# A change to a kernel

A Trainium2 kernel in raw Bass. Each change is traced through the code before it is run; then its result is given, and at the end why.

## The inputs

From the reference program:

~~~python
D_MODEL = 1024
BATCH = 1
SEQ = 256
DEPTH = 2
N_A = DEPTH // 2
N_B = DEPTH - N_A
M_HEADS = 4
M_DQK = 128
M_DV = D_MODEL // M_HEADS
M_CHUNK = 64
M_SPLITS = [M_HEADS * M_DQK, 2 * M_HEADS * M_DQK, 2 * M_HEADS * M_DQK + M_HEADS * M_DV,
            2 * M_HEADS * M_DQK + 2 * M_HEADS * M_DV, 2 * M_HEADS * M_DQK + 2 * M_HEADS * M_DV + M_HEADS]
M_IN = 2 * M_HEADS * M_DQK + 2 * M_HEADS * M_DV + 2 * M_HEADS
A_HEADS = 8
A_DH = D_MODEL // A_HEADS
ROT_DIM = A_DH // 4
ROPE_THETA = 500000.0
MOBA_BLOCK = 256
MOBA_TOPK = 3
Q_BLOCK = 128
D_FF = 2816
CONV_W = 3
EPS = 1e-6
D_CONV = 512
CONV_WIDTH = 31
N_HEADS = 8
D_HEAD_OUT = 64
D_ATTN = N_HEADS * D_HEAD_OUT
D_MIX = D_CONV + D_ATTN
Q_LORA = 256
KV_LORA = 128
N_IDX_HEADS = 8
D_IDX = 64
TOPK_MAX = 256
N_BUCKETS = 32
MAX_DISTANCE = 128
SPLIT_SIZES = (D_CONV, D_CONV, D_CONV, Q_LORA, KV_LORA, D_IDX, N_IDX_HEADS, D_ATTN)
D_IN_PROJ = sum(SPLIT_SIZES)
_drawn_inputs = setup_inputs
def setup_inputs(seed=0):
    out = dict(first_inputs(seed))
    for name, value in second_inputs(seed + 1).items():
        if name != "x":
            out[name + "_2"] = value
    return out
def setup_inputs(seed=0):
    import zlib
    import numpy as np
    out = dict(_drawn_inputs(seed))
    spreads = {}
    factors = {'kv_norm': 3.752,
     'k_norm': 4.663,
     'b_norm': 5.331,
     'b_q_norm': 4.8,
     'f_conv_b': 2.697,
     'conv_b_2': 3.037,
     'conv_ln_b_2': 4.277,
     'conv_ln_g_2': 2.87,
     'q_norm_g_2': 3.891,
     'kv_norm_g_2': 4.371,
     'g_post_2': 2.717}
    for name, (base, spread) in spreads.items():
        noise = np.random.default_rng([zlib.crc32(name.encode()), seed]).standard_normal(out[name].shape)
        drawn = base * np.exp(spread * noise) if base else spread * noise
        out[name] = __import__('jax').numpy.asarray(drawn.astype(out[name].dtype))
    for name, factor in factors.items():
        out[name] = (out[name] * factor).astype(out[name].dtype)
    return out
~~~

## The kernel

This version passes the check below. Parts that the changes do not touch are left out, as marked.

~~~python
from contextlib import ExitStack
import numpy as np
import concourse.bass as bass
from concourse import mybir
F32 = mybir.dt.float32
ALU = mybir.AluOpType
ACT = mybir.ActivationFunctionType
AX = mybir.AxisListType
P = 128
T = 256
TB = T // P
D = 1024
DC = D // P
EPS = 1e-6
M_HEADS, M_DQK, M_DV = 4, 128, 256
A_HEADS, A_DH = 8, 128
ROT = A_DH // 4
HALF = ROT // 2
D_FF = 2816
FF_STEPS = D_FF // 256
DEPTH = 2
D_CONV, TAPS = 512, 31
CC = D_CONV // P
IDX_HEADS, D_IDX = 8, 64
TOPK = 64
IDX_ORDER = ((0, 2), (1, 3), (4, 6), (5, 7), (0, 2, 4, 6), (1, 3, 5, 7))
BUCKETS, MAX_DISTANCE = 32, 128
NEG = -1e30
CAUSAL = -3.0e38
PICKED = -3.4e38
RING = 8
DIAG = P + T
COLS = {}
_n = 0
for _name, _rows in ([("f_conv_w0", 132), ("f_conv_b0", 44), ("f_conv_w1", 132), ("f_conv_b1", 44),
                      ("a_norm", 8), ("f_norm", 16), ("kv_norm", 8), ("b_norm", 8), ("a_h_norm", 8),
                      ("k_norm", 1), ("b_q_norm", 1), ("c_2", 8), ("b_ada_2", 48), ("g_pre_2", 16),
                      ("conv_w_2", 248), ("conv_b_2", 8), ("conv_ln_g_2", 8), ("conv_ln_b_2", 8),
                      ("q_norm_g_2", 4), ("kv_norm_g_2", 2), ("g_post_2", 16)]):
    COLS[_name] = (_n, _rows)
    _n += _rows
NCOL = -(-_n // P) * P
NTURN = NCOL // P
CONST = {}
_n = 0
for _name, _w in (("ident", P), ("flip", P), ("mask_st", T), ("mask_ts", DIAG), ("mask_top", DIAG),
                  ("cos", TB * HALF), ("sin", TB * HALF), ("head_col", 16), ("head_row", 4 * P),
                  ("bucket", 3 * P)):
    CONST[_name] = (_n, _w)
    _n += _w
NCONST = _n
def shape_constants():
    c = np.zeros((P, NCONST), np.float32)
    def put(name, a):
        c[:a.shape[0], CONST[name][0]:CONST[name][0] + a.shape[1]] = a
    p = np.arange(P)
    put("ident", np.eye(P, dtype=np.float32))
    put("flip", np.eye(P, dtype=np.float32)[::-1])
    later = np.where(p[None, :] < p[:, None], NEG, 0.0)
    put("mask_st", np.concatenate([later, np.zeros((P, P))], 1))
    ahead = p[None, :] > p[:, None]
    for name, v in (("mask_ts", NEG), ("mask_top", CAUSAL)):
        m = np.where(ahead, v, 0.0)
        put(name, np.concatenate([m, np.zeros((P, P)), m], 1))
    inv = np.float32(500000.0) ** (-np.arange(0, ROT, 2, dtype=np.float32) / np.float32(ROT))
    ang = np.arange(T, dtype=np.float32)[:, None] * inv.astype(np.float32)[None, :]
    for name, f in (("cos", np.cos), ("sin", np.sin)):
        t = f(ang).astype(np.float32).reshape(TB, P, HALF)
        put(name, t.transpose(1, 0, 2).reshape(P, TB * HALF))
    hc = np.zeros((P, 4, 4))
    hr = np.zeros((4, 4, P))
    for h in range(4):
        hc[:, h, h] = 1
        hr[h, h, :] = 1
    put("head_col", hc.reshape(P, 16))
    put("head_row", hr.reshape(4, 4 * P))
    dist = np.maximum(T - 1 - np.arange(3 * P), 0)
    exact = BUCKETS // 2
    near = np.maximum(dist, 1).astype(np.float32)
# ... lines 80 to 84 left out
def model(nc, I, out):
    with ExitStack() as ctx:
        def sb(name, shape):
            return ctx.enter_context(nc.sbuf_tensor(name, shape, F32))
        sems = {}
        def S(name):
            if name not in sems:
                sems[name] = ctx.enter_context(nc.semaphore(name))
            return sems[name]
# ... lines 94 to 110 left out
        pb = [ctx.enter_context(nc.psum_tensor(f"bank{i}", [P, 512], F32)) for i in range(8)]
        def W(a, b):
            return work[:, a:b]
        def pc(name, w, at=0):
            a = CONST[name][0] + at
            return consts[:, a:a + w]
        def col(name, i):
            return cols[:, bass.ds(COLS[name][0] + i, 1)]
        def three(ap, n):
            return ap.rearrange("p (a b) -> p a b", a=n)
# ... lines 121 to 133 left out
        scratch = nc.dram_tensor("bias_rows", (8, 3 * P), F32)
        pstage = three(W(0, NCOL), NTURN)
        a_xq = three(W(0, 2048), DC)
        a_qT = three(W(0, 2048), 8)
# ... lines 138 to 186 left out
        def cut(w, c, n=256):
            return w.rearrange("(k p) n -> p k n", p=P)[:, :, c:c + n]
        def slot(n):
            return ring[:, n % RING, :]
        def slot8(n):
            return slot(n).rearrange("p (k n) -> p k n", k=8)
        HQ = M_HEADS * M_DQK
        loads = [[(slot8(n), cut(I["a_w_in"][0], 256 * n))] for n in range(12)]
        loads += [[(slot8(n), cut(I["a_w_out"][0], 256 * (n - 12)))] for n in range(12, 16)]
        loads += [[(slot8(n), cut(I["w_kv"], 256 * (n - 16)))] for n in range(16, 20)]
        loads += [[(slot8(n), cut(I["b_w_q"][0], 256 * (n - 20)))] for n in range(20, 24)]
        loads += [[(slot8(n), cut(I["w_kv"], D + 256 * (n - 24)))] for n in range(24, 28)]
        loads += [[(slot8(n), cut(I["b_w_o"][0], 256 * (n - 28)))] for n in range(28, 32)]
        O_VAL, O_GATE, O_GC, O_CQ, O_KV, O_KI, O_WI, O_GA = 0, 512, 1024, 1536, 1792, 1920, 1984, 1992
        for l in range(DEPTH):
            n = 32 + 16 * l
            w = I["w_in_2"][l]
            loads.append([(slot8(n), cut(w, O_CQ))])
            s = slot8(n + 1)
            loads.append([(s[:, :, 0:192], cut(w, O_KV, 192)), (s[:, :, 192:256], cut(w, O_KI, 64))])
            for i, c in ((2, O_VAL), (3, O_GATE)):
                loads.append([(slot8(n + i), cut(w, c))])
            loads.append([(slot(n + 4).rearrange("p (k n) -> p k n", k=2),
                           I["w_uq_2"][l].rearrange("(k p) n -> p k n", p=P))])
            for i, c in enumerate((O_VAL + 256, O_GATE + 256, O_GC, O_GC + 256, O_GA, O_GA + 256)):
                loads.append([(slot8(n + 5 + i), cut(w, c))])
            loads.append([(slot(n + 11).rearrange("p (k n) -> p k n", k=CC),
                           I["w_pw2_2"][l].rearrange("(k p) n -> p k n", p=P))])
            loads += [[(slot8(n + 12 + i), cut(I["w_out_2"][l], 256 * i))] for i in range(4)]
        landed = [0] * RING
        ring_count = []
        for n, parts in enumerate(loads):
            landed[n % RING] += 16 * len(parts)
            ring_count.append(landed[n % RING])
        def arrived(eng, n):
            eng.wait_ge(S(f"ring{n % RING}"), ring_count[n])
        def product(eng, n):
            eng.wait_ge(S("product"), n + 1)
        param_total = [0]
        block = ctx.enter_context(nc.Block())
        @block.sync
        def _(sp):
            def load(n):
                if n >= RING:
                    product(sp, n - RING)
                for dst, src in loads[n]:
                    sp.dma_start(dst, src).then_inc(S(f"ring{n % RING}"), 16)
            def load_ffn(f, i, par, first):
                up = I["f_w_up"][f].rearrange("(k p) n -> p k n", p=P)
                down = I["f_w_down"][f].rearrange("(k p) n -> p k n", p=P)
                g = FF_STEPS * f + i
                if not first:
                    sp.wait_ge(S("up_done"), g - 1)
                for j, c in enumerate((i * 256, D_FF + i * 256)):
                    sp.dma_start(fring[:, par, j, :].rearrange("p (k n) -> p k n", k=8),
                                 up[:, :, bass.ds(c, 256)]).then_inc(S(f"f_up{par}"), 16)
                if not first:
                    sp.wait_ge(S("down_done"), g - 1)
                sp.dma_start(fring[:, par, 2, :].rearrange("p (k n) -> p k n", k=2),
                             down[:, bass.ds(2 * i, 2), :]).then_inc(S(f"f_down{par}"), 16)
            def load_ada(l, k):
                src = I["w_ada_2"][l].rearrange("(k p) n -> p k n", p=P)
                for half in range(2):
                    sp.wait_ge(S("ada_free"), 2 * (8 * l + k) + half + 1)
                    sp.dma_start(f_ada[:, half, :].unsqueeze(1),
                                 src[:, bass.ds(k, 1), 1536 * half:1536 * half + 1536])\
                        .then_inc(S(f"ada{half}"), 16)
            def ffn_loads(f):
                sp.wait_ge(S("up_done"), FF_STEPS * f + 1)
                with sp.Fori(0, 4) as j:
                    for s in range(2):
                        load_ada(f, 2 * j + s)
                        load_ffn(f, 2 * j + s + 2, (FF_STEPS * f + s) % 2, False)
                load_ffn(f, FF_STEPS - 1, (FF_STEPS * f + FF_STEPS - 1) % 2, False)
            for n in range(RING):
                load(n)
            load_ffn(0, 0, 0, True)
            load_ffn(0, 1, 1, True)
            for n in range(8, 24):
                load(n)
            ffn_loads(0)
            load_ffn(1, 0, 1, False)
            load_ffn(1, 1, 0, False)
            for n in range(24, 40):
                load(n)
            ffn_loads(1)
            sp.wait_ge(S("down_done"), 2 * FF_STEPS)
            sp.wait_ge(S("rows_out"), 16)
            sp.dma_start(skew, bass.AP(scratch, 0, [[1, P], [3 * P, 8], [1, T]])).then_inc(S("skew_in"), 16)
            for l in range(DEPTH):
                if l > 0:
                    sp.wait_ge(S("uv_done"), 2 * l)
                w = I["w_in_2"][l].rearrange("(k p) n -> p k n", p=P)
                sp.dma_start(w_widx, w[:, :, O_WI:O_WI + 8]).then_inc(S("small_in"), 16)
                sp.dma_start(w_qidx, I["w_qidx_2"][l].rearrange("(k p) n -> p k n", p=P))\
                    .then_inc(S("small_in"), 16)
                sp.dma_start(w_uv, I["w_uv_2"][l].rearrange("h p n -> p h n")).then_inc(S("small_in"), 16)
                for n in (range(40, 48) if l == 0 else range(48, 64)):
                    load(n)
            sp.wait_ge(S("y_cp"), 4)
            sp.dma_start(out[0].rearrange("(b p) n -> p b n", p=P), y_rows).then_inc(S("stored"), 16)
            sp.wait_ge(S("stored"), 16)
        @block.gpsimd
        def _(pool):
            nc.gpsimd.memset(ones[:, :], 1.0).then_inc(S("ones_set"), 1)
            nc.gpsimd.memset(m_gw[:, :, :], 0.0).then_inc(S("gw_zero"), 1)
            for l in range(DEPTH):
                for h in range(8):
                    n = 8 * l + h
                    pool.wait_ge(S("kmask_done"), l + 1)
                    if h == 0:
                        pool.wait_ge(S("bias_cp"), 8)
                    if n >= 2:
                        pool.wait_ge(S("sc_read"), 8 + n - 1)
                    nc.gpsimd.tensor_tensor(am[h % 2], biasT[:, h, :], kmask, ALU.add)\
                        .then_inc(S("am_done"), 1)
        @block.scalar
        def _(act):
            done = [0]
            def link(ins):
                done[0] = done[0] + 1
                ins.then_inc(S("act_step"), 1)
                return done[0]
            def after(n):
                act.wait_ge(S("act_step"), n)
            def root(nn, src, tmp, dst):
                act.wait_ge(S("ms_done"), nn + 1)
                if nn >= 1:
                    act.wait_ge(S("rstd_done"), nn)
                after(link(nc.scalar.activation(tmp, src, ACT.Ln)))
                nc.scalar.activation(dst, tmp, ACT.Exp, scale=-0.5).then_inc(S("guess_done"), 1)
            def squares(k):
                for half in range(2):
                    act.wait_ge(S("h_ready"), k + 1)
                    nc.scalar.activation(sq[:, 4 * half:4 * half + 4, :], hT[:, 4 * half:4 * half + 4, :],
                                         ACT.Square).then_inc(S("sq_done"), 1)
            act.dma_start(x_rows[:, 0, :], I["x"][0, 0:P, :]).then_inc(S("x_in"), 16)
            act.dma_start(x_rows[:, 1, :], I["x"][0, P:T, :]).then_inc(S("x_in"), 16)
            act.dma_start(consts[:, :], I["consts"]).then_inc(S("const_in"), 16)
            flat = {"f_conv_w0": I["f_conv_w"][0].rearrange("j (c p) -> j c p", p=P),
                    "f_conv_w1": I["f_conv_w"][1].rearrange("j (c p) -> j c p", p=P),
                    "f_conv_b0": I["f_conv_b"][0].rearrange("(c p) -> c p", p=P),
                    "f_conv_b1": I["f_conv_b"][1].rearrange("(c p) -> c p", p=P)}
            n_param = 0
            for name, (at, n) in COLS.items():
                src = I[name] if name in I else flat[name]
                if name in ("kv_norm", "k_norm"):
                    src = src.rearrange("(c p) -> c p", p=P)
                elif name in I and name != "conv_w_2":
                    src = src.rearrange("l (c p) -> (l c) p", p=P)
                elif name == "conv_w_2":
                    src = src.rearrange("l j (c p) -> (l j c) p", p=P)
                elif "conv_w" in name:
                    src = src.rearrange("j c p -> (j c) p")
                done_rows = 0
                while done_rows < n:
                    r = at + done_rows
                    m = min(n - done_rows, P - r % P)
                    act.dma_start(pstage[r % P:r % P + m, r // P, :], src[done_rows:done_rows + m, :])\
                        .then_inc(S("param_in"), 16)
                    n_param += 1
                    done_rows += m
            param_total[0] = 16 * n_param
            act.wait_ge(S("gw_zero"), 1)
            w = I["a_w_in"][0].rearrange("(k p) n -> p k n", p=P)
            act.dma_start(m_gw[:, :, 0:4], w[:, :, 3072:3076]).then_inc(S("gw_in"), 16)
            act.dma_start(m_gw[:, :, 32:36], w[:, :, 3076:3080]).then_inc(S("gw_in"), 16)
            act.dma_start(sml[0:4, 160:161], I["a_b_gates"][0, 0, :].unsqueeze(1)).then_inc(S("gb_in"), 16)
            act.dma_start(sml[32:36, 160:161], I["a_b_gates"][0, 1, :].unsqueeze(1)).then_inc(S("gb_in"), 16)
            act.dma_start(sml[0:BUCKETS, 161:169], I["rel_bias_2"]).then_inc(S("rb_in"), 16)
            act.dma_start(sml[:, 64:96], I["k_norm"][0:ROT].partition_broadcast(P)).then_inc(S("gbc_in"), 16)
            act.dma_start(sml[:, 96:128], I["b_q_norm"][0, 0:ROT].partition_broadcast(P)).then_inc(S("gbc_in"), 16)
            act.wait_ge(S("params_turned"), 2)
            nc.scalar.activation(cols[:, 0:512], pb[4][:, :], ACT.Copy).then_inc(S("cols_done"), 1)
            nc.scalar.activation(cols[:, 512:NCOL], pb[5][:, 0:NCOL - 512], ACT.Copy)\
                .then_inc(S("cols_done"), 1)
            squares(0)
            act.wait_ge(S("rowsT_done"), 1)
            nc.scalar.activation(work[0:8, 11904:12288], pb[6][0:8, 0:3 * P], ACT.Copy)\
                .then_inc(S("rows_done"), 1)
            act.wait_ge(S("rows_done"), 1)
            act.dma_start(scratch.ap(), work[0:8, 11904:12288]).then_inc(S("rows_out"), 16)
            root(0, ms[:, 0:T], lny[:, 0:T], rstd[:, 0:T])
            act.wait_ge(S("fabs_done"), 1)
            after(link(nc.scalar.activation(rows[32:36, 2, :], rows[32:36, 1, :], ACT.Exp, scale=-1.0)))
            nc.scalar.activation(rows[32:36, 3, :], rows[32:36, 2, :], ACT.Ln, bias=1.0)\
                .then_inc(S("fln_done"), 1)
            for s in range(4):
                product(act, 4 + s)
                if s == 0:
                    act.wait_ge(S("rcol_done"), 1)
                for b in range(TB):
                    nc.scalar.activation(m_v[:, b, 256 * s:256 * s + 256], pb[(6 + s) % 8][:, 256 * b:256 * b + 256],
                                         ACT.Copy, scale=rcol[:, b:b + 1]).then_inc(S("m_v_out"), 1)
            act.wait_ge(S("m_rows_done"), 1)
            nc.scalar.activation(rows[0:4, 3, :], rows[0:4, 2, :], ACT.Exp, scale=-1.0)\
                .then_inc(S("floor_done"), 1)
            def decay(h):
                act.wait_ge(S("m_tmp"), h + 1)
                if h == 0:
                    act.wait_ge(S("ccol_done"), 1)
                e = m_e[h % 2]
                nc.scalar.activation(e[:, 0:T], e[:, 0:T], ACT.Exp, bias=sml[:, h:h + 1])\
                    .then_inc(S("m_exp"), 1)
                nc.scalar.activation(e[:, T:DIAG], e[:, T:DIAG], ACT.Exp, bias=sml[:, 4 + h:5 + h])\
                    .then_inc(S("m_exp"), 1)
            def numer(h):
                act.wait_ge(S("m_num_done"), h + 1)
                bank = pb[h % 2][:, :].rearrange("p (a b) -> p a b", a=2)
                nc.scalar.activation(m_num[:, 2 * h:2 * h + 2, :], bank, ACT.Copy).then_inc(S("m_num_out"), 1)
                if h >= 2:
                    act.wait_ge(S("m_sqs"), h - 1)
                nc.scalar.activation(m_sqn[:, 2 * (h % 2):2 * (h % 2) + 2, :], bank, ACT.Square)\
                    .then_inc(S("m_num_out"), 1)
# ... lines 401 to 410 left out
            def ffn(f):
                def step(g, i, par):
                    act.wait_ge(S("u_ready"), g + 1)
                    act.wait_ge(S("act_ready"), g)
                    for v in range(2):
                        for c in range(2):
                            n = 22 * v + 2 * i + c
                            nc.scalar.activation(f_t[v][:, c, :], f_u[:, v, c, 0:T], ACT.Identity,
                                                 bias=col(f"f_conv_b{f}", n),
                                                 scale=col(f"f_conv_w{f}", n)).then_inc(S("tap0_done"), 1)
                    act.wait_ge(S("gate_conv"), g + 1)
                    nc.scalar.activation(f_sg.rearrange("p (a b) -> p a b", a=2), f_t[1], ACT.Silu)\
                        .then_inc(S("silu_done"), 1)
                g0 = FF_STEPS * f
                for i in (0, 1):
                    step(g0 + i, i, (g0 + i) % 2)
                with act.Fori(0, 4) as j:
                    for s in range(2):
                        i = 2 * j + s + 2
                        step(g0 + i, i, (g0 + s) % 2)
                step(g0 + FF_STEPS - 1, FF_STEPS - 1, (g0 + FF_STEPS - 1) % 2)
            squares(1)
            root(2, ms[:, 0:T], lny[:, 0:T], rstd[:, 0:T])
            nc.scalar.activation(cact[:, :], cols[:, COLS["c_2"][0]:COLS["c_2"][0] + 8], ACT.Silu)\
                .then_inc(S("cact_done"), 1)
            ffn(0)
# ... lines 437 to 439 left out
            def rows_out(s):
                product(act, 16 + s)
                dst = (a_kt, a_qt, a_v)[s // 4]
                for b in range(TB):
                    c = 256 * (s % 4)
                    nc.scalar.activation(dst[:, b, c:c + 256], pb[banks[s]][:, 256 * b:256 * b + 256],
                                         ACT.Copy, scale=rcol[:, b:b + 1]).then_inc(S("tok_out"), 1)
            def head_squares(i):
                act.wait_ge(S("tok_out"), 8 * (i + 1))
                if i == 0:
                    act.wait_ge(S("rows_out"), 16)
                if i == 1:
                    act.wait_ge(S("rot_done"), 1)
                src = (a_kt, a_qt)[i]
                nc.scalar.activation(a_sq, src.rearrange("p a b -> p (a b)"), ACT.Square)\
                    .then_inc(S("hsq_done"), 1)
                root(4 + i, sml[:, 0:16], sml[:, 16:32], sml[:, 32:48])
# ... lines 457 to 471 left out
            def attention(a, oT):
                for n in range(10):
                    if n < 8:
                        h = 8 * a + n
                        act.wait_ge(S("max_done"), h + 1)
                        for b, (x, y) in enumerate(((0, P), (P, DIAG))):
                            at = 136 + 2 * (n % 2) + b
                            nc.scalar.activation(p_sb[n % 2][:, x:y], sc_sb[n % 2][:, x:y], ACT.Exp,
                                                 bias=sml[:, at:at + 1], accum_out=sml[:, at + 4:at + 5])\
                                .then_inc(S("exp_done"), 1)
                    if 1 <= n < 9:
# ... lines 483 to 495 left out
            for m in range(2):
                act.wait_ge(S("bias_turned"), m + 1)
                for half in range(2):
                    src = three(pb[2 * m + half][:, :], 2)
                    dst = biasT[:, 4 * m + 2 * half:4 * m + 2 * half + 2, :]
                    nc.scalar.activation(dst[:, :, 0:P], src[:, :, P:T], ACT.Copy).then_inc(S("bias_cp"), 1)
                    nc.scalar.activation(dst[:, :, P:DIAG], src, ACT.Copy).then_inc(S("bias_cp"), 1)
            def layer(l):
                nn = 7 + 4 * l
# ... lines 505 to 548 left out
                for c in range(CC):
# ... lines 550 to 552 left out
                    nc.scalar.activation(b_y[:, c, :], b_a[:, c, 0:T], ACT.Identity,
                                         bias=col("conv_b_2", 4 * l + c),
                                         scale=col("conv_w_2", 124 * l + c)).then_inc(S("conv0_done"), 1)
                act.wait_ge(S("yn_done"), l + 1)
                nc.scalar.activation(sq[:, 0:4, :], b_yn, ACT.Square).then_inc(S("ynsq_done"), 1)
# ... lines 558 to 577 left out
        def _(pe):
            mm = nc.tensor.matmul
            def feat(n, bank, x, w=None, nk=DC, chunks=2, at=0, x_ready=None, last_of_slot=True):
                w = slot8(n) if w is None else w
                arrived(pe, n)
                for c in range(chunks):
                    for k in range(nk):
                        if c == 0 and x_ready is not None:
                            x_ready(k)
                        last = mm(bank[:, T * c:T * (c + 1)], w[:, k, at + P * c:at + P * (c + 1)], x[:, k, :],
                                  start=(k == 0), stop=(k == nk - 1))
                return last.then_inc(S("product"), 1) if last_of_slot else last
            def token(n, bank, x, x_ready=None):
                arrived(pe, n)
                for b in range(TB):
                    for k in range(DC):
                        if b == 0 and x_ready is not None:
                            x_ready(k)
                        last = mm(bank[:, T * b:T * (b + 1)], x[:, k, P * b:P * (b + 1)], slot8(n)[:, k, :],
                                  start=(k == 0), stop=(k == DC - 1))
                last.then_inc(S("product"), 1)
            def ss(n, bank, src=None):
                pe.wait_ge(S("sum_done"), n + 1)
                mm(bank, ones[:, 0:P], sq[:, 0, :] if src is None else src, start=True, stop=True)\
                    .then_inc(S("ss_done"), 1)
            def token_rstd(bank):
                for b in range(TB):
                    last = nc.tensor.transpose(bank[:, P * b:P * (b + 1)], rstd[:, P * b:P * (b + 1)], ident)
                last.then_inc(S("rcol_turned"), 1)
            def xg_ready(base):
                return lambda k: pe.wait_ge(S("xg_ready"), base + k + 1)
            pe.wait_ge(S("const_in"), 16)
            pe.wait_ge(S("x_in"), 32)
            for m in range(4):
                for c in range(2):
                    for b in range(TB):
                        last = nc.tensor.transpose(pb[m][:, T * c + P * b:T * c + P * b + P],
                                                   x_rows[:, b, P * (2 * m + c):P * (2 * m + c + 1)], ident)
                last.then_inc(S("x_turned"), 1)
            pe.wait_ge(S("param_in"), param_total[0])
            for bank, r0, r1 in ((pb[4], 0, 4), (pb[5], 4, NTURN)):
                for r in range(r0, r1):
                    last = nc.tensor.transpose(bank[:, P * (r - r0):P * (r - r0 + 1)], pstage[:, r, :], ident)
                last.then_inc(S("params_turned"), 1)
            pe.wait_ge(S("rb_in"), 16)
            mm(pb[6][0:8, 0:3 * P], sml[0:BUCKETS, 161:169], pc("bucket", 3 * P)[0:BUCKETS, :],
               start=True, stop=True).then_inc(S("rowsT_done"), 1)
            pe.wait_ge(S("ones_set"), 1)
            feat(0, pb[0], xg, x_ready=xg_ready(0))
            feat(1, pb[1], xg)
            pe.wait_ge(S("cols_done"), 2)
            ss(0, pb[5][:, 0:T])
            feat(2, pb[2], xg)
            feat(3, pb[3], xg)
            pe.wait_ge(S("gw_in"), 32)
            for k in range(DC):
                last = mm(pb[4][0:64, 0:T], m_gw[:, k, :], xg[:, k, :], start=(k == 0), stop=(k == DC - 1))
            last.then_inc(S("m_gate_proj"), 1)
            pe.wait_ge(S("rstd_done"), 1)
            token_rstd(pb[5])
            pe.wait_ge(S("rows_done"), 1)
            token(4, pb[6], xg)
            token(5, pb[7], xg)
            pe.wait_ge(S("m_q_out"), 2)
            token(6, pb[0], xg)
            token(7, pb[1], xg)
            pe.wait_ge(S("m_rows_done"), 1)
            pe.wait_ge(S("rcol_done"), 1)
            for b in range(TB):
                last = nc.tensor.transpose(pb[5][:, 4 * b:4 * b + 4], rows[0:4, 5, P * b:P * (b + 1)],
                                           pc("ident", 4)[0:4, :])
            last.then_inc(S("ccol_turned"), 1)
            head_row = pc("head_row", 4 * P)[0:4, :]
            def spread(h, row, sem):
                last = mm(pb[4 + h // 2][:, T * (h % 2):T * (h % 2 + 1)], head_row[:, P * h:P * (h + 1)], row,
                          start=True, stop=True)
                if h % 2:
                    last.then_inc(S(sem), 1)
# ... lines 656 to 660 left out
            def m_scores(h):
                if h == 0:
                    pe.wait_ge(S("m_k_out"), 2)
                if h >= 2:
                    pe.wait_ge(S("m_p"), h - 1)
                bank = pb[2 + h % 2]
                mm(bank[:, 0:T], m_k[:, h, 0:P], m_q[:, h, :], start=True, stop=True)
                mm(bank[:, T:DIAG], m_k[:, h, P:T], m_q[:, h, P:T], start=True, stop=True)\
                    .then_inc(S("m_scores"), 1)
            def m_square_sum(h):
                pe.wait_ge(S("m_sqs"), h + 1)
                mm(pb[6][0:4, T:2 * T], pc("head_col", 16)[:, 4 * h:4 * h + 4], m_sqn[:, 2 * (h % 2), :],
                   start=False, stop=(h == 3), skip_group_check=True).then_inc(S("m_sums"), 1)
            m_scores(0)
            m_scores(1)
            for h in range(M_HEADS):
# ... lines 677 to 683 left out
                sel = pc("head_col", 16)[:, 4 * h:4 * h + 4]
                mm(pb[6][0:4, 0:T], sel, pt[:, 0:T], start=(h == 0), stop=False, skip_group_check=True)
                mm(pb[6][0:4, P:T], sel, pt[:, T:DIAG], start=False, stop=(h == 3), skip_group_check=True)
                if h >= 2:
                    pe.wait_ge(S("m_num_out"), 2 * (h - 1))
                for c in range(2):
                    o = T * c
                    at = M_DV * h + P * c
                    mm(pb[h % 2][:, o:o + T], m_v[:, 0, at:at + P], pt[:, 0:T], start=True, stop=False)
                    last = mm(pb[h % 2][:, o + P:o + T], m_v[:, 1, at:at + P], pt[:, T:DIAG],
                              start=False, stop=True)
                last.then_inc(S("m_num_done"), 1)
                if h < 2:
# ... lines 697 to 707 left out
            def ffn(f, nth):
                g0 = FF_STEPS * f
                def up(g, par, turn, x_ready=None):
                    if x_ready is None:
                        pe.wait_ge(S("u_ready"), g - 1)
                    pe.wait_ge(S(f"f_up{par}"), 32 * turn)
                    for j in range(2):
                        w = fring[:, par, j, :].rearrange("p (k n) -> p k n", k=8)
                        for c in range(2):
                            for k in range(DC):
                                if x_ready is not None and j == 0 and c == 0:
                                    x_ready(k)
                                last = mm(pb[4 + 2 * par + j][:, T * c:T * (c + 1)], w[:, k, P * c:P * (c + 1)],
                                          xg[:, k, :], start=(k == 0), stop=(k == DC - 1))
                    last.then_inc(S("up_done"), 1)
                def down(g, par, turn, first=False, end=False):
                    pe.wait_ge(S(f"f_down{par}"), 16 * turn)
                    pe.wait_ge(S("act_ready"), g + 1)
                    w = fring[:, par, 2, :].rearrange("p (k n) -> p k n", k=2)
                    for k in range(2):
                        for m in range(DC):
                            last = mm(pb[m // 2][:, T * (m % 2):T * (m % 2 + 1)], w[:, k, P * m:P * (m + 1)],
                                      f_act[:, par, T * k:T * (k + 1)],
                                      start=(first and k == 0 and m % 2 == 0), stop=(end and k == 1),
                                      skip_group_check=True)
                    last.then_inc(S("down_done"), 1)
# ... lines 734 to 739 left out
                else:
                    pe.wait_ge(S("u_ready"), g0 - 0)
                    up(g0 + 1, 1 - p, (g0 + 1) // 2 + 1, x_ready=lambda k: None)
                down(g0, p, g0 // 2 + 1, first=True)
                with pe.Fori(0, 4) as j:
                    for s in range(2):
                        g = 2 * j + (g0 + s + 2)
                        up(g, (g0 + s) % 2, j + ((g0 + s) // 2 + 2))
                        down(g - 1, (g0 + s + 1) % 2, j + ((g0 + s - 1) // 2 + 2))
                g = g0 + FF_STEPS - 1
                up(g, g % 2, g // 2 + 1)
                down(g - 1, (g - 1) % 2, (g - 1) // 2 + 1)
# ... lines 752 to 762 left out
            def attention(a, q, k, v, between=None):
                for n in range(10):
# ... lines 765 to 781 left out
                    if n >= 2:
# ... lines 783 to 787 left out
                        bank = pb[4 + n % 2]
                        mm(bank[:, 0:T], v(0, n - 2), pt[:, 0:T], start=True, stop=False)
                        mm(bank[:, P:T], v(1, n - 2), pt[:, T:DIAG], start=False, stop=True)\
                            .then_inc(S("o_done"), 1)
            pe.wait_ge(S("mod_red"), 6)
# ... lines 793 to 802 left out
            for s, bank in ((7, 0), (8, 1), (9, 2), (10, 3), (11, 4)):
                pe.wait_ge(S("tok_out"), 2 * (s - 7 if s < 11 else 4) + 2)
                token(16 + s, pb[bank], a_xq if s == 7 else xg)
            for i, src in ((0, a_kt), (1, a_qt)):
                pe.wait_ge(S("rot_done"), i + 1)
                for m in range(4):
                    if i == 0 and m == 0:
                        pe.wait_ge(S("tok_out"), 16)
                        pe.wait_ge(S("rcol_done"), 2)
                    if i == 1 and m == 0:
                        pe.wait_ge(S("tok_out"), 24)
                    bank = pb[(5, 6, 7, 0, 1, 2, 3, 4)[4 * i + m]]
                    for c in range(2):
                        for b in range(TB):
                            h = 2 * m + c
                            last = nc.tensor.transpose(bank[:, T * c + P * b:T * c + P * (b + 1)],
                                                       src[:, b, P * h:P * (h + 1)], ident)
                    last.then_inc(S("a_turned"), 1)
            pe.wait_ge(S("turn_out"), 8)
# ... lines 822 to 837 left out
            def layer(l):
# ... lines 839 to 847 left out
                last.then_inc(S("widx_done"), 1)
                ss(ns + 1, pb[3][:, :], src=sq[:, 1:3, :].rearrange("p a b -> p (a b)"))
                pe.wait_ge(S("cq_out"), 6 * l + 6)
                feat(n + 2, pb[0], xg)
# ... lines 852 to 862 left out
                for m in range(4):
                    feat(n + 4, pb[4 + m], b_cqn, w=w_uq, nk=2, at=256 * m, last_of_slot=(m == 3))
                pe.wait_ge(S("wcol_done"), l + 1)
                feat(n + 4, pb[2], b_cqn, w=w_qidx, nk=2, at=0, last_of_slot=False).then_inc(S("qi_proj"), 1)
                pe.wait_ge(S("kvt_out"), l + 1)
                feat(n + 4, pb[3], b_cqn, w=w_qidx, nk=2, at=256, last_of_slot=False)\
                    .then_inc(S("qi_proj"), 1)
                pe.wait_ge(S("uq_out"), 4 * l + 4)
# ... lines 871 to 892 left out
                for m in range(2):
                    feat(n + 11, pb[m], b_z, w=w_pw2, nk=CC, at=256 * m, last_of_slot=(m == 1))
                pe.wait_ge(S("y2_conv"), l + 1)
                pe.wait_ge(S("gates_out"), 4 * l + 4)
# ... lines 897 to 920 left out
        def _(dve):
            v = nc.vector
            done = [0, 0]
            def link(ins):
                ins.then_inc(S("dve_step"), 1)
                done[1] += 1
                return done[0] + done[1]
            def after(n):
                dve.wait_ge(S("dve_step"), n)
            def then(ins):
                after(link(ins))
            def mean_square(n, bank, dst, size):
                dve.wait_ge(S("ss_done"), n + 1)
                return v.tensor_scalar(dst, bank, 1.0 / size, EPS, ALU.mult, ALU.add)
            def newton(nn, a, y, t):
                dve.wait_ge(S("guess_done"), nn + 1)
                then(v.tensor_tensor(t, y, y, ALU.mult))
                then(v.tensor_tensor(t, t, a, ALU.mult))
                then(v.tensor_scalar(t, t, -0.5, 1.5, ALU.mult, ALU.add))
                v.tensor_tensor(y, y, t, ALU.mult).then_inc(S("rstd_done"), 1)
                dve.wait_ge(S("rstd_done"), nn + 1)
            def fold(x, n, last):
                while n > 2:
                    n //= 2
                    then(v.tensor_tensor(x[:, 0:n, :], x[:, 0:n, :], x[:, n:2 * n, :], ALU.add))
                v.tensor_tensor(x[:, 0, :], x[:, 0, :], x[:, 1, :], ALU.add).then_inc(S(last), 1)
            def gained(k, dst, name, sem, at=0):
                for c in range(DC):
                    v.tensor_scalar(dst[:, c, :], hT[:, c, :], col(name, at + c), None, ALU.mult)\
                        .then_inc(S(sem), 1)
            def residual_norm(n, nn):
                dve.wait_ge(S("sq_done"), 2 * (n if n < 4 else 4 + (n - 4) // 5) + 2)
                fold(sq, DC, "sum_done")
            def add_output(first):
                for m in range(4):
                    product(dve, first + m)
                    x = hT[:, 2 * m:2 * m + 2, :]
                    last = v.tensor_tensor(x, x, three(pb[m][:, :], 2), ALU.add)
                    n = link(last)
                after(n)
            dve.wait_ge(S("cols_done"), 2)
            for m in range(4):
                dve.wait_ge(S("x_turned"), m + 1)
                then(v.tensor_copy(hT[:, 2 * m:2 * m + 2, :], three(pb[m][:, :], 2)))
            v.tensor_scalar(sml[:, 128:129], cols[:, COLS["k_norm"][0]:COLS["k_norm"][0] + 1], 1.0, None,
                            ALU.mult).then_inc(S("h_ready"), 1)
            v.tensor_scalar(sml[:, 129:130], cols[:, COLS["b_q_norm"][0]:COLS["b_q_norm"][0] + 1], 1.0, None,
                            ALU.mult).then_inc(S("ada_free"), 2)
            dve.wait_ge(S("ada_free"), 2)
# ... lines 970 to 992 left out
            lf, B, c, M = rows[0:4, 1, :], rows[0:4, 4, :], rows[0:4, 5, :], rows[0:4, 6, :]
            then(v.scalar_tensor_tensor(lf, f, 0.0, rows[32:36, 3, :], ALU.min, ALU.subtract))
            then(v.tensor_tensor_scan(B, ones[0:4, :], lf, 0.0, ALU.mult, ALU.add))
            then(v.tensor_tensor(c, rows[0:4, 0, :], B, ALU.subtract))
# ... lines 997 to 1001 left out
            def m_decay(h):
                dve.wait_ge(S("m_spread"), h // 2 + 1)
                if h >= 2:
                    dve.wait_ge(S("m_p"), h - 1)
                src = pb[4 + h // 2][:, T * (h % 2):T * (h % 2 + 1)]
                e = m_e[h % 2]
                v.tensor_tensor(e[:, 0:T], src, pc("mask_st", T), ALU.add)
                v.tensor_tensor(e[:, T:DIAG], src[:, P:T], pc("mask_st", P), ALU.add).then_inc(S("m_tmp"), 1)
            m_decay(0)
            m_decay(1)
# ... lines 1012 to 1043 left out
            for h in range(M_HEADS):
                dve.wait_ge(S("f_spread"), h // 2 + 1)
                dve.wait_ge(S("m_num_out"), 8)
                x = m_num[:, 2 * h:2 * h + 2, :]
                src = pb[4 + h // 2][:, T * (h % 2):T * (h % 2 + 1)].unsqueeze(1).broadcast_to([P, 2, T])
                then(v.tensor_tensor(x, x, src, ALU.mult))
                dve.wait_ge(S("m_o_gate"), h + 1)
                product(dve, 11)
# ... lines 1052 to 1057 left out
            def ffn(f, nth, nn):
                v.memset(f_u[:, :, :, 0:2], 0.0).then_inc(S("h_ready"), 1)
                dve.wait_ge(S("h_ready"), 2 * f + 2)
                gained(1, xg, "f_norm", "xg_ready", at=8 * f)
                residual_norm(nth, nn)
                g0 = FF_STEPS * f
                mean_square(nth, pb[6 - 2 * (g0 % 2)][:, 0:T], ms[:, 0:T], D).then_inc(S("ms_done"), 1)
                dve.wait_ge(S("ms_done"), nn + 1)
                newton(nn, ms[:, 0:T], rbc, nwt[:, 0:T])
                def step(g, i, par, ada=None):
# ... lines 1068 to 1073 left out
                    for tap in (1, 2):
                        marks = [] if tap == 1 else marks
                        new = []
                        for q in (1, 0):
                            for c in range(2):
                                n = 22 * q + 2 * i + c
                                if tap == 1 and c == 0:
                                    dve.wait_ge(S("tap0_done"), 4 * g + 2 * q + 2)
                                if tap == 2:
                                    after(marks[len(new)])
                                ins = v.scalar_tensor_tensor(f_t[q][:, c, :], f_u[:, q, c, tap:tap + T],
                                                             col(f"f_conv_w{f}", 44 * tap + n), f_t[q][:, c, :],
                                                             ALU.mult, ALU.add)
                                if tap == 2 and q == 1 and c == 1:
                                    ins.then_inc(S("gate_conv"), 1)
                                    new.append(None)
                                else:
                                    new.append(link(ins))
                        marks = new
                    if ada is not None:
# ... lines 1094 to 1106 left out
                def ada_turn(g, half):
                    return 2 + 16 * f + 2 * (g - g0 - 2) + half + 1
# ... lines 1109 to 1121 left out
                done[0], done[1] = 0, start + 4 * per
                i = FF_STEPS - 1
                step(g0 + i, i, (g0 + i) % 2)
                dve.wait_ge(S("down_done"), g0 + FF_STEPS)
                for m in range(4):
                    x = hT[:, 2 * m:2 * m + 2, :]
                    n = link(v.tensor_tensor(x, x, three(pb[m][:, :], 2), ALU.add))
                after(n)
            def modulation(l):
                for m in range(6):
                    dve.wait_ge(S("ada_turned"), 6 * l + m + 1)
                    v.tensor_reduce(mod[:, l, 4 * m:4 * m + 4],
                                    pb[4 + m % 4][:, :].rearrange("p (c k) -> p c k", c=4), AX.X, ALU.add)\
                        .then_inc(S("mod_red"), 1)
                dve.wait_ge(S("mod_red"), 6 * l + 6)
                a = COLS["b_ada_2"][0] + 24 * l
                then(v.tensor_tensor(mod[:, l, :], mod[:, l, :], cols[:, a:a + 24], ALU.add))
            ffn(0, 1, 2)
# ... lines 1140 to 1177 left out
            def attention(a, scale, added):
                for n in range(9):
                    if n < 8:
# ... lines 1181 to 1187 left out
                        dve.wait_ge(S("sc_read"), h + 1)
                        at = 136 + 2 * (n % 2)
                        v.tensor_reduce(sml[:, at:at + 1], x[:, 0:P], AX.X, ALU.max, negate=True)
                        v.tensor_reduce(sml[:, at + 1:at + 2], x[:, P:DIAG], AX.X, ALU.max, negate=True)\
                            .then_inc(S("max_done"), 1)
                    if n >= 1:
                        h = 8 * a + n - 1
                        dve.wait_ge(S("exp_done"), 2 * (h + 1))
                        p, at = p_sb[(n - 1) % 2], 140 + 2 * ((n - 1) % 2)
                        then(v.reciprocal(sml[:, at + 4:at + 6], sml[:, at:at + 2]))
                        v.tensor_scalar(p[:, 0:P], p[:, 0:P], sml[:, at + 4:at + 5], None, ALU.mult)
                        v.tensor_scalar(p[:, P:DIAG], p[:, P:DIAG], sml[:, at + 5:at + 6], None, ALU.mult)\
                            .then_inc(S("p_ready"), 1)
            attention(0, A_DH ** -0.5, lambda n: pc("mask_ts", DIAG))
# ... lines 1202 to 1205 left out
            def layer(l):
                n, nn, ns = 32 + 16 * l, 7 + 4 * l, 4 + 5 * l
                gp, gq = sml[:, 148:156], sml[:, 172:180]
                a = COLS["g_pre_2"][0] + 8 * l
                then(v.scalar_tensor_tensor(gp, mod[:, l, 8:16], 1.0, cols[:, a:a + 8], ALU.add, ALU.mult))
                a = COLS["g_post_2"][0] + 8 * l
                then(v.tensor_tensor(gq, mod[:, l, 16:24], cols[:, a:a + 8], ALU.mult))
                residual_norm(ns, nn)
# ... lines 1214 to 1234 left out
                def glu(i):
                    dve.wait_ge(S("glu_gate"), 2 * l + i + 1)
                    product(dve, n + (2, 5)[i])
                    v.tensor_tensor(b_a[:, 2 * i:2 * i + 2, TAPS - 1:TAPS - 1 + T], three(pb[0][:, :], 2), b_sg,
                                    ALU.mult).then_inc(S("glu_done"), 1)
# ... lines 1240 to 1302 left out
                def masked(h):
                    dve.wait_ge(S("am_done"), 8 * l + h + 1)
                    return am[h % 2]
# ... lines 1306 to 1324 left out
INPUTS = ["x", "a_norm", "a_w_in", "a_b_gates", "a_h_norm", "a_w_out", "kv_norm", "w_kv", "k_norm", "b_norm",
# ... lines 1326 to 1329 left out
def kernel(**inputs):
# ... lines 1331 to 1334 left out
    for name in INPUTS:
        a = np.ascontiguousarray(inputs[name])
        arrays[f"in_{name}"] = a
        handles[name] = nc.dram_tensor(f"in_{name}", a.shape, mybir.dt.from_np(a.dtype), kind="ExternalInput").ap()
    a = shape_constants()
    arrays["in_consts"] = a
    handles["consts"] = nc.dram_tensor("in_consts", a.shape, F32, kind="ExternalInput").ap()
    out = nc.dram_tensor("out", (1, T, D), F32, kind="ExternalOutput").ap()
# ... lines 1343 to 1345 left out
~~~

## The check

Each version is built for the chip and then run in the instruction-level simulator with its race detector on. The run must end, and the outputs must be finite and agree with the reference within bounds. A version can fail by a data race, a semaphore race, a deadlock, NaN or inf, wrong values, a read of memory that it has not written, or a refusal by the build. The simulator fills memory that was never written with NaN and refuses most reads of bytes that still belong to an earlier tile.

## Change 1, to the kernel above

~~~diff
--- before.py
+++ after.py
@@ -255,10 +255,12 @@
                 sp.wait_ge(S("up_done"), FF_STEPS * f + 1)
                 with sp.Fori(0, 4) as j:
                     for s in range(2):
+                        load_ffn(f, 2 * j + s + 2, (FF_STEPS * f + s) % 2, False)
                         load_ada(f, 2 * j + s)
-                        load_ffn(f, 2 * j + s + 2, (FF_STEPS * f + s) % 2, False)
                 load_ffn(f, FF_STEPS - 1, (FF_STEPS * f + FF_STEPS - 1) % 2, False)
             for n in range(RING):
+                if n == 2:
+                    sp.wait_ge(S("param_in"), 16)
                 load(n)
             load_ffn(0, 0, 0, True)
             load_ffn(0, 1, 1, True)
~~~

### Trace

1. The diff by hunk.
   - Hunk 1, in `ffn_loads(f)`: inside `sp.Fori(0, 4)`, `load_ffn` for step `2*j+s+2` now precedes `load_ada(f, 2*j+s)`. It touches `fring`, `f_ada`, and semaphores `up_done`, `down_done`, `ada_free`, `f_up0/1`, `f_down0/1`, `ada0/1`.
   - Hunk 2, in the first ring loop: before `load(2)` the sync queue waits `S("param_in") >= 16`. It touches no buffer.

2. Hunk 1, slot reuse. Does the earlier `load_ffn` overwrite live weights? It keeps both of its waits. For f=0, first trip j=0, s=0: g=2, par 0. It waits `up_done >= 1` before slots 0 and 1 of `fring[:, 0]`, and `down_done >= 1` before slot 2. These mean that `up(0)` and `down(0)`, the previous users of par 0, have completed. Trip j=2, s=1 gives g=7, par 1, with waits at 6: `up(5)` and `down(5)`. The trailing load gives g=10, waits 9: `up(8)` and `down(8)`. Reuse is held by the waits inside the function, not by position.

3. Hunk 1, counts. `f_up{par}` rises 32 per step and `f_down{par}` 16, in the same order per parity as before. For g=2 the tensor side waits `32 * 2` and, in `down(g)`, `16 * 2`; both totals remain reachable. `load_ada` waits `2*(8*l+k)+half+1` before either half is replaced: for k=0 the values are 1 and 2, supplied by the vector queue's early `then_inc(S("ada_free"), 2)`. For f=1 they begin at 17 and 18.

4. Hunk 1, cycle. Can `load_ffn` now wait on work that needs an ada load queued behind it? New order: ffn 2, ada 0, ffn 3, ada 1, ffn 4, ada 2.
   - `ada_turn(g, half)` is `2 + 16*f + 2*(g-g0-2) + half + 1`, so step g0+2 works on ada chunk 0.
   - ffn 2 needs `down(0)`, ffn 3 needs `down(1)`: steps before chunk 0.
   - ffn 4 needs `down(2)`, so step 2 and ada 0, which is already ahead in the queue. Ada 1 needs chunk 0 freed, thus step 2, whose weights are ffn 2, also ahead.
   - At the end ffn 9 needs step 7 and ada 5; ada 7 needs step 8 and ffn 8; ffn 10 needs step 8 and ada 6. All are ahead.
   
   No cycle appears. The interior of `step` is partly left out; this pairing rests on `ada_turn`.

5. Hunk 1, `f_ada` overlay. Each ada load moves later on the same queue, and its `ada_free` wait stays, so it starts under at least the old conditions. Nothing is exposed earlier there.

6. Hunk 2, who raises `param_in`? Only the scalar queue: `act.dma_start(pstage[...], ...).then_inc(S("param_in"), 16)` in the `while done_rows < n` loop. `COLS` holds 21 names, several of them crossing a 128-row boundary, so more than 21 transfers add 16 each. No wait separates them. The first two, both from `f_conv_w0`, are 128 rows and then 4 rows.

7. Hunk 2, liveness. Could the sync queue stall for ever? The scalar queue reaches these transfers after only `x` and `consts` issues, without a wait, and the total far exceeds 16. The semaphore only rises. The wait ends.

8. Hunk 2, meaning of 16. Which transfer meets it? The Trainium skill's page on DMA bandwidth and descriptors states that a transfer's 16 comes as separate engine completions, that completion is not FIFO per issuing engine, and that transfers sharing one semaphore can fill each other's count. With more than 21 in flight, the value 16 can be a mixture: part from the 128-row transfer, part from the 4-row one or those of `f_conv_b0`. No single increment set satisfies `>= 16`.

9. Comparison with the existing waits. `param_in` is otherwise waited at `param_total[0]`, the sum of all transfers, so there every increment is required. `x_in` is waited at 32 for two transfers, `gw_in` at 32 for two, and a ring semaphore at its cumulative total for all parts issued. The new wait stops partway through a set of unordered increments, which none of those do.

10. Does data depend on it? `load(2)` writes `ring` slot 2 from `a_w_in`; it reads nothing in `pstage`. Values therefore stay right, but the wait itself is a semaphore race: different increments can meet it.

11. Weighing. Hunk 1 closes on the retained `up_done`/`down_done` waits and queue order. Hunk 2 carries an ambiguous wait on every schedule, met near the start. No data race, hang or wrong value follows from printed lines. The forecast is a semaphore race report on `param_in` at 16.

Verdict before the run: it fails with a semaphore race (chance of passing: 7 in 100).

### Result

The version failed with a semaphore race.

~~~text
SemaphoreRace: SP (I-55) waits for semaphore $102 param_in >= 16, which can be met by Activation (I-471) (incremented it to 16) and also by Activation (I-495) (incremented it to 400): on hardware the wait may pass after either.
~~~

## Trying a fix

Steps 8 to 10 of the trace found this fault: SP's I-55 is the added wait on `param_in` at 16. Activation's I-471 and I-495 are 25 instructions inclusive, matching 25 transfers and a total of 400. Waiting for that whole total leaves no subset able to satisfy it; `param_total[0]` may still be 0 when the sync body is built, so the sum comes from `COLS`.

~~~diff
--- before.py
+++ after.py
@@ -261,5 +261,5 @@
             for n in range(RING):
                 if n == 2:
-                    sp.wait_ge(S("param_in"), 16)
+                    sp.wait_ge(S("param_in"), 16 * sum(-(-(a + m) // P) - a // P for a, m in COLS.values()))
                 load(n)
             load_ffn(0, 0, 0, True)
~~~

The expression counts the 128-row pieces of each entry: two each for `f_conv_w0` and `f_conv_w1`, three for `conv_w_2`, one for each of the other 18, so 25 and 400. All increments are then required, as in the tensor queue's wait. The scalar queue issues them without waiting on the ring, so no cycle arises. A wrong count would race or hang. The remaining risk is a fault in hunk 1 that this message hid, through left-out lines of `step`. Chance of passing: 91 in 100.

The patched version passed the check.

The run confirms that waiting for all 25 transfers removes the race and that the version with both hunks ends correctly in the simulator; it was not run on a chip, and no run tested hunk 1 alone. The patch cures the fault for the check. It gives up the early release: `load(2)` and the loads behind it wait for every parameter piece. A semaphore of its own for the first transfer would keep that release.

## Why change 1 failed

The rule that decides the case is that a wait on a semaphore shared by several DMAs in flight is unambiguous only if it counts every increment that is ordered neither after the wait nor after the increments it counts. The 25 transfers here are ordered in neither way, so the value must be their sum. It rests on the Trainium skill's DMA page, as step 8 says. Before the change the tensor queue's wait at `param_total[0]` was the only printed wait on `param_in`, and the first eight ring loads needed no wait, since nothing had used their slots.

A chip may pass the wait early, as the message says, but the printed code shows no harm: `load(2)` reads weights from DRAM, writes ring slot 2 and uses nothing from `pstage`. The chip was not run.

On a chip. Only the checker objects to this; by the code and the pages no harm to the result on a chip follows (not run).

The trace in hindsight. The forecast of a semaphore race was right. Steps 8 and 9 decided it, and they hold. Step 4's order recounts: ffn 10 waits at 9, so it needs step 8 and ada 6, both ahead in the queue. That step rested on `ada_turn` because parts of `step` are left out. The patched version keeps hunk 1's reordering and passed, which settles the doubt about a cycle there for the simulator only.

To carry over. When a new wait is placed on a semaphore that several in-flight DMAs increment, check that it counts every increment that could arrive before it passes. It may leave out an increment that is ordered after the wait itself, or after the increments it counts. A value that leaves out any other increment names no particular transfer, even if no data depends on it.
